# A change to a kernel

A Trainium2 kernel in raw Bass. Each change is traced through the code before it is run; then its result is given, and at the end why.

## The inputs

From the reference program:

~~~python
D_MODEL = 1024
BATCH = 1
SEQ = 512
DEPTH = 2
N_A_LAYERS = DEPTH // 2
N_B_LAYERS = DEPTH - N_A_LAYERS
D_FF = ((8 * D_MODEL // 3 + 255) // 256) * 256
N_FFN_PER_LAYER = 2
POOL_WINDOWS = (2, 4, 8, 16)
POOL_GROUPS = len(POOL_WINDOWS)
POOL_GROUP_DIM = D_MODEL // POOL_GROUPS
ATTN_GROUPS = ((128, 1), (512, 4), (2048, 16))
N_ATTN_GROUPS = len(ATTN_GROUPS)
HEAD_DIM = 64
HEADS_PER_GROUP = D_MODEL // (2 * HEAD_DIM)
QKV_WIDTH = N_ATTN_GROUPS * HEADS_PER_GROUP * HEAD_DIM
O_WIDTH = HEADS_PER_GROUP * HEAD_DIM
ROPE_THETA = 10000.0
N_NORMS_PER_LAYER = 6
RMS_EPS = 1e-6
NEG_BIG = -1e30
CTX_LEN = 256
GRID_W = 64
N_MIXERS = 4
GROUP_W = D_MODEL // N_MIXERS
D_MIX = GROUP_W * N_MIXERS
HG_DK = 64
HG_DV = 64
HG_HEADS = GROUP_W // HG_DV
HG_CHUNK = 64
GA_HEADS = GROUP_W // HEAD_DIM
GA_KV = GA_HEADS // 2
DF_V = 64
DF_QK = DF_V // 2
DF_HEADS = GROUP_W // DF_V
WN_HEADS = GROUP_W // HEAD_DIM
WN_KV = WN_HEADS // 2
WINDOW = 128
Q_BLOCK = 128
LN_EPS = 1e-5
def setup_inputs(seed=0):
    out = dict(first_inputs(seed))
    for name, value in second_inputs(seed + 1).items():
        if name != "x":
            out[name + "_2"] = value
    return out
def setup_inputs(seed=0):
    import zlib
    import numpy as np
    out = dict(_drawn_inputs(seed))
    spreads = {}
    factors = {'ctx_2': 8.0,
     'c_ctx_2': 4.564,
     'b_ada_2': 7.286,
     'hg_lb_logits_2': 8.0,
     'hg_norm_g_2': 8.0,
     'ga_q_norm_g_2': 8.0,
     'ga_k_norm_g_2': 8.0,
     'df_lambda_2': 8.0,
     'df_subln_g_2': 8.0,
     'wn_sink_2': 8.0}
    for name, (base, spread) in spreads.items():
        noise = np.random.default_rng([zlib.crc32(name.encode()), seed]).standard_normal(out[name].shape)
        drawn = base * np.exp(spread * noise) if base else spread * noise
        out[name] = __import__('jax').numpy.asarray(drawn.astype(out[name].dtype))
    for name, factor in factors.items():
        out[name] = (out[name] * factor).astype(out[name].dtype)
    return out
~~~

## The kernel

This version passes the check below. Parts that the changes do not touch are left out, as marked.

~~~python
import math
from contextlib import ExitStack, nullcontext
import numpy as np
import concourse.bass as bass
from concourse import mybir
from concourse.alu_op_type import AluOpType as ALU
F32 = mybir.dt.float32
F32R = mybir.dt.float32r
BF16 = mybir.dt.bfloat16
I32 = mybir.dt.int32
ACT = mybir.ActivationFunctionType
AX = mybir.AxisListType
P = 128
D = 1024
KC = D // P
SEQ, CTX = 512, 256
TOK = SEQ + CTX
# ... lines 18 to 22 left out
NEG = -1e30
HEAD = 64
# ... lines 25 to 36 left out
FOUR = 4 * P
# ... lines 38 to 44 left out
PAR_AT, _at = {}, 0
for _n, _w in PAR_WIDTHS.items():
    PAR_AT[_n] = _at
    _at += _w
NPAR = _at
# ... lines 50 to 57 left out
MASKS = ("ident", "g0diag", "g0prev", "g1diag", "g1off", "g2diag", "g2off", "wprev", "wnext", "blk32")
# ... lines 59 to 70 left out
        first = (d // 32) % 2 == 0
# ... lines 72 to 83 left out
        first = ((p // h) % 2 == 0)[:, None]
# ... lines 85 to 88 left out
    bias = lambda ok: np.where(ok, 0.0, NEG)
# ... lines 90 to 97 left out
    masks = np.concatenate([m[n] for n in MASKS], 1)
# ... lines 99 to 105 left out
ATTENDS = (("global", 0), ("global", 1), ("diff", 0), ("diff", 1), ("window", 0), ("window", 1))
FIRST_TILES = ("kq", "q", "qk", "qk", "qk", "q")
LATER_TILES = ("vg", "g", "vg", "vg", "vg", "g")
ATTEND_FILLS = [[(w, a) for w in LATER_TILES[a]] + [(w, a + 1) for w in "".join(FIRST_TILES[a + 1:a + 2])] for a in range(len(ATTENDS))]
ATTEND_TILES = [(w, 0) for w in FIRST_TILES[0]] + [t for f in ATTEND_FILLS for t in f]
Q_AT = (5, 6, 7, 6, 7, "e0")
K_AT = (4, 4, 5, "e0", "e1", "e1")
# ... lines 113 to 116 left out
        for part in FF_PARTS:
# ... lines 118 to 131 left out
        for hp in range(A_HEADS // 2):
# ... lines 133 to 140 left out
        for hp in range(2):
            for c in (0, 22, 4, 2, 6):
                w(c + hp)
        for what, a in ATTEND_TILES:
# ... lines 145 to 158 left out
    for layer in range(DEPTH):
# ... lines 160 to 166 left out
    at = lambda b: [LOADED[first + 4 * b + j] for j in range(4)]
    b = 0
    while b < blocks:
        e, step = b + 1, None
# ... lines 171 to 202 left out
def lay_out_parameters(a):
    fm = lambda v: v.reshape(-1, P).T
    both = lambda v: np.concatenate([v, v], 1).T
    every = lambda v: np.broadcast_to(v.reshape(1, -1), (P, v.size))
    cc = np.stack([a["c_2"][0], a["c_ctx_2"]]).reshape(2, KC, P).transpose(2, 1, 0).reshape(P, -1)
    parts = {
# ... lines 209 to 216 left out
    units = []
# ... lines 218 to 224 left out
def score_units(a, layer):
    kind, units = ATTENDS[a][0], []
    for i in range(NQ if layer < DEPTH - 1 else LQ):
        runs, masks = [(0, 0, SEQ), (SEQ, SEQ, CTX)], []
        if i >= LQ:
            runs = [(0, SEQ, CTX)]
        elif kind == "window":
            near = [j for j in range(i - 1, i + 2) if 0 <= j < LQ]
            runs = [(0, SEQ, CTX)]
            for b, j in enumerate(near):
                at = CTX + b * P
                if runs[-1][1] + runs[-1][2] == j * P and at % 512:
                    runs[-1] = (*runs[-1][:2], runs[-1][2] + P)
                else:
                    runs.append((at, j * P, P))
                if j != i:
                    masks.append((at, "wprev" if j < i else "wnext"))
        n = sum(r[2] for r in runs)
        if kind == "diff":
            for h in range(2):
                units.append(dict(i=i, lanes=[(HEAD * h + HEAD // 2 * m, HEAD // 2, h) for m in range(2)], runs=runs, masks=masks, n=n))
        else:
            units.append(dict(i=i, lanes=[(HEAD * h, HEAD, h) for h in range(2)], runs=runs, masks=masks, n=n))
    return units
def value_groups(a, layer):
    kind, groups = ATTENDS[a][0], []
    for j in (LQ, LQ + 1):
        groups.append(dict(j=j, q0=0, n=SEQ, masks=[]))
    for j in range(LQ):
        lo, hi = (max(j - 1, 0), min(j + 2, LQ)) if kind == "window" else (0, LQ)
        masks = [((i - lo) * P, "wnext" if i > j else "wprev") for i in range(lo, hi) if i != j and kind == "window"]
        groups.append(dict(j=j, q0=lo * P, n=(hi - lo) * P, masks=masks))
    if layer < DEPTH - 1:
# ... lines 258 to 275 stand in the diff
    def take(self, name, k=1):
        at = self.n.get(name, 0)
        self.n[name] = at + k
        return at
    def at(self, name):
        return self.n.get(name, 0)
# ... lines 282 to 286 left out
def build(nc, wts, par, con, tab, masks, levels, pos, x, ctx_in, out, scratch, stop=None):
    ctx = ExitStack()
    with ctx:
# ... lines 290 to 303 left out
        lrow = sb("lrow", [P, TOK], F32R)
        ones_r = sb("ones_r", [P, P], F32R)
# ... lines 306 to 309 left out
        pr = sb("pr", [P, NPAR])
# ... lines 311 to 314 left out
        ps = ctx.enter_context(nc.psum_tensor("ps", [P, 8, 512], F32))
        ada_all = ada[:, :, :, :].rearrange("p l m s -> p (l m) s")
        def col(name, i=0, n=1):
# ... lines 318 to 323 left out
        eps_c, ln_eps_c, one_c = sm[:, 0:1], sm[:, 1:2], sm[:, 2:3]
# ... lines 325 to 369 left out
        scores_full, negm_ready, scores_done = sem("scores_full"), sem("negm_ready"), sem("scores_done")
        parts_ready, t0_ready, sq2_ready, head_rstd = sem("parts_ready"), sem("t0_ready"), sem("sq2_ready"), sem("head_rstd")
        fv_ready, v_ready, aux_full, aux_done = sem("fv_ready"), sem("v_ready"), sem("aux_full"), sem("aux_done")
        gate_in, gate_ready = sem("gate_in"), sem("gate_ready")
        den_given, sink_ready, sink_added, lnd_ready = sem("den_given"), sem("sink_ready"), sem("sink_added"), sem("lnd_ready")
        lcol_ready, lt_full, lrow_ready = sem("lcol_ready"), sem("lt_full"), sem("lrow_ready")
        st_full, exp_done, v_used, o_free = sem("st_full"), sem("exp_done"), sem("v_used"), sem("o_free")
        osq_ready, orms_full, orms_ready = sem("osq_ready"), sem("orms_full"), sem("orms_ready")
        block = ctx.enter_context(nc.Block())
        def runs(n):
            return [(0, SEQ), (SEQ, CTX)] if n == TOK else [(0, n)]
        flat = ps[:, :, :].rearrange("p b n -> p (b n)")
        def banks(b, n):
            return flat[:, b * 512:b * 512 + n]
# ... lines 384 to 386 left out
        for layer in range(DEPTH):
            PHASES += [("ada", layer), ("scan", layer, 0), ("scan", layer, 1), ("attend", layer), ("mix", layer)]
        PHASES = PHASES[:stop]
        H_TOTAL = KC * (1 + sum(p[0] in ("ffn", "pool", "dilated", "mix") for p in PHASES))
        t0, ta, tbuf = area(0, TOK), area(TOK, SEQ), area(TOK + SEQ, SEQ)
        sq2 = area(TOK, TOK)
        fv2, v2, nlv, sg2, lcol = (area(TOK + 1024 + i * TOK, TOK) for i in range(5))
        pring = [area(6 * TOK + 1024 + i * SEQ, SEQ) for i in range(8)]
# ... lines 395 to 401 stand in the diff
        levels_of = [area(SX + i * LEVELS * P, LEVELS * P) for i in range(2)]
        SX += 2 * LEVELS * P
        qi = [area(SX + i * P, P) for i in range(3)]
        kd = [area(SX + (3 + i) * P, P) for i in range(2)]
# ... lines 406 to 420 left out
        def parts_of(at):
            if at == "e0":
                return ex[:, 0, :], ex[:, 1, :]
            if at == "e1":
                return ex[:, 2, :], ex[:, 3, :]
            return ahk(at, TOK), alk(at, TOK)
        def scale_of(kind):
            return (HEAD // 2 if kind == "diff" else HEAD) ** -0.5
        def out_tiles(layer):
            return NQ if layer < DEPTH - 1 else LQ
# ... lines 431 to 456 left out
        def groups(unit):
# ... lines 458 to 469 left out
        def far_products(way):
            out_ = []
            for l, s0, q0, n in ((6, 0, 64, 64), (5, 0, 32, 32), (5, 64, 96, 32)):
                if way:
                    s0, q0 = q0, s0
# ... lines 475 to 480 left out
        def x_parts(layer=None):
# ... lines 482 to 516 left out
        def _(pool):
            c = Tally()
            def remainder(n):
                pool.wait_ge(hi_done, n + 1)
                pool.tensor_tensor(wl[:, n % SPLIT, :], raw[:, LOADED[n] % RAW, :], wh[:, n % SPLIT, :].bitcast(F32),
                                   ALU.subtract).then_inc(lo_done, 1)
            def remainders(upto):
                n0 = c.at("tile")
                blocks = (upto - n0) // 4
                for b, times, _ in even_runs(n0, blocks):
                    with turns(pool, times) as i:
                        for j in range(4):
                            n = n0 + 4 * b + j
                            pool.wait_ge(hi_done, i * 4 + (n + 1))
                            pool.tensor_tensor(wl[:, n % SPLIT, :], raw[:, LOADED[n] % RAW, :], wh[:, n % SPLIT, :].bitcast(F32),
                                               ALU.subtract).then_inc(lo_done, 1)
# ... lines 533 to 552 left out
            def low_parts(parts, ready):
                for src, hi, lo in parts:
                    pool.wait_ge(part_hi, c.take("part") + 1)
                    pool.tensor_tensor(lo, src, hi.bitcast(F32), ALU.subtract).then_inc(ready, 1)
# ... lines 557 to 569 left out
        def _(act):
            c = Tally()
            def own(ins):
                c.take("own")
                ins.then_inc(act_own, 1)
                act.wait_ge(act_own, c.at("own"))
# ... lines 576 to 665 left out
            def attend_dilated(scale):
# ... lines 667 to 672 left out
                def evacuate(i):
                    for b, blocks in enumerate(groups(units[i])):
                        c.take("group")
                        if b % 2 == 0:
                            act.wait_ge(pt_full, c.at("group"))
                            if i >= 2:
                                act.wait_ge(o_full, u0 + i - 1)
                            n = len(blocks) * P
                            act.activation(pt[i % 2][:, blocks[0] * P:blocks[0] * P + n],
                                           ps[:, (c.at("group") - 1) % 2, 0:n], ACT.Copy).then_inc(pt_act, 1)
                for i, u in enumerate(units):
                    n = len(u["blocks"]) * P
                    act.wait_ge(neg_ready, u0 + i + 1)
                    if i >= len(p):
                        act.wait_ge(pt_full, ends[i - len(p)])
                    act.activation(p[i % len(p)][:, 0:n], slot(i, u), ACT.Exp, bias=neg1[:, i % 2:i % 2 + 1],
                                   scale=scale, accum_out=den[:, i % 3:i % 3 + 1]).then_inc(p_ready, 1)
# ... lines 690 to 724 left out
            def decays(s, t, way, layer):
# ... lines 726 to 730 left out
                last = t * P + (P - 1 if way == 0 else 0)
# ... lines 732 to 777 left out
            def head_square(a, what, n_tok):
                act.wait_ge(t0_ready, c.take("t0") + 1)
                act.activation(sq2[:, 0:n_tok], t0[:, 0:n_tok], ACT.Square).then_inc(sq2_ready, 1)
            def head_rstd_of(n, n_tok):
# ... lines 782 to 784 left out
                act.activation(b, b, ACT.Exp, scale=-0.5).then_inc(head_rstd, 1)
# ... lines 786 to 789 left out
            def fill_end(a, layer, what, n):
                if what == "v":
                    c.take("aux")
                elif ATTENDS[a][0] == "global" and what in "kq":
# ... lines 794 to 804 stand in the diff
                        gate_silu(n_tok)
                    elif ATTENDS[a][0] == "global" and what in "kq":
# ... lines 807 to 859 stand in the diff
                for k in range(KC):
                    get(d2a, "d2a")
                    if k >= 2:
                        get(p2a, "p2a")
                    n_tok = out_tiles(layer) * P
                    give(act.activation(lnsq(k)[:, 0:n_tok], hc[:, k, 0:n_tok], ACT.Square), a2p, "a2p")
                get(p2a, "p2a", 2)
                b = banks(6, n_tok)
                own(act.activation(b, b, ACT.Ln, bias=ln_eps_c, scale=1.0 / D))
# ... lines 869 to 883 left out
        def _(pe):
# ... lines 885 to 940 left out
            def turn_ada():
                pe.wait_ge(ada_taken, c.at("ada group") + 1)
# ... lines 943 to 1027 left out
                def scores(i):
                    u = units[i]
                    if i >= 2:
                        pe.wait_ge(p_ready, u0 + i - 1)
                    if i >= 1 and over(u) and over(units[i - 1]):
                        pe.wait_ge(p_ready, u0 + i)
                    for b, n in key_runs(i, u):
                        g, j, _ = u["blocks"][b]
                        masked = [a for a in range(b, b + n) if u["blocks"][a][2] is not None]
                        out_ = slot(i, u)[:, b * P:(b + n) * P]
                        ins = pe.matmul(out_, q(u, g), k(u, g, j, n), start=True, stop=not masked, skip_group_check=True)
                        for a in masked:
                            ins = pe.matmul(slot(i, u)[:, a * P:(a + 1) * P], mask("ident"), mask(u["blocks"][a][2]),
                                            start=False, stop=a == masked[-1], skip_group_check=True)
                    ins.then_inc(s_full, 1)
# ... lines 1043 to 1056 left out
                def values(i, last_group):
                    u = units[i]
                    for s, count in evacuated[last_group - len(groups(u)):last_group]:
                        pe.wait_ge(pt_act if s == "pt_act" else pt_dve, count)
                    if i >= 1:
                        pe.wait_ge(o_taken, u0 + i)
                    n = len(u["blocks"])
                    for b, (g, j, m) in enumerate(u["blocks"]):
                        ins = pe.matmul(o_psum, pt[i % 2][:, b * P:(b + 1) * P], v(u, g, j), start=b == 0, stop=b == n - 1)
                    ins.then_inc(o_full, 1)
# ... lines 1067 to 1159 left out
            def step(s, t, full):
                pe.wait_ge(kdt_ready, s + 1)
                pe.wait_ge(state_ready, s + c.at("way"))
                if full:
# ... lines 1164 to 1167 left out
                    for h in range(2):
                        vv = sv[:, t * P + h * HEAD:t * P + (h + 1) * HEAD]
# ... lines 1170 to 1195 left out
            def half_tile(n, n_tok, part):
                cols = runs(n_tok)
# ... lines 1198 to 1201 left out
            def fill_end(a, layer, what, n):
                if what == "v":
                    pe.wait_ge(fv_ready, c.take("fv") + 1)
                    for i in range(NQ):
                        ins = pe.transpose(flat[:, (2 * (n % 2)) * 512 + i * P:(2 * (n % 2)) * 512 + (i + 1) * P], fv2[:, i * P:(i + 1) * P], ident)
                    c.take("aux")
                    ins.then_inc(aux_full, 1)
                elif ATTENDS[a][0] == "global" and what in "kq":
                    pe.wait_ge(sq2_ready, c.take("sq2") + 1)
                    for b, (at, w) in enumerate(runs(tokens(what, layer))):
                        ins = pe.matmul(ps[:, 2 * (n % 2) + b, 0:w], const("blk"), sq2[:, at:at + w], start=True, stop=True)
                    c.take("aux")
                    ins.then_inc(aux_full, 1)
            def add_mask(lanes, name, last):
                for out_ in lanes:
                    ins = pe.matmul(out_, mask("ident"), mask(name), start=False, stop=last, skip_group_check=True)
# ... lines 1218 to 1322 stand in the diff
                n_tok = out_tiles(layer) * P
                y_hi = lambda k, run: ah[:, k * TOK + run[0]:k * TOK + run[0] + run[1]]
                y_lo = lambda k, run: al[:, k * TOK + run[0]:k * TOK + run[0] + run[1]]
                for m in range(KC):
                    wide(y_hi, y_lo, n_tok)
                for k in range(KC):
                    get(d2p, "d2p")
                    for b, (at, w) in enumerate(runs(n_tok)):
# ... lines 1331 to 1343 left out
        def _(dve):
            c = Tally()
            def own(ins):
                c.take("own")
                ins.then_inc(dve_own, 1)
                dve.wait_ge(dve_own, c.at("own"))
# ... lines 1350 to 1392 left out
            def down_loop(first, with_ada=False):
                n0 = c.take("tile", KC)
                with dve.Fori(0, KC // 4) as i:
# ... lines 1396 to 1404 left out
                    if with_ada:
# ... lines 1406 to 1408 left out
                        dve.tensor_copy(rows, ps[0:2, 6, :]).then_inc(ada_taken, 1)
# ... lines 1410 to 1412 left out
            def ffn_phase(layer, i):
                x_from_h(norm_gain(layer, 4 * i))
                for number, part in enumerate(FF_PARTS):
                    n0 = c.take("tile", 2 * part)
                    s0, o0, a0 = c.take("sil", part), c.take("own", part), c.take("a", part)
                    with dve.Fori(0, part // 2) as it:
                        for j in range(2):
# ... lines 1420 to 1427 left out
                            dve.tensor_tensor(lo, tt[:, j, :], hi.bitcast(F32), ALU.subtract).then_inc(a_ready, 1)
# ... lines 1429 to 1720 left out
            def fill_take(a, layer, what):
                kind, n_tok = ATTENDS[a][0], tokens(what, layer)
                n = tile()
                src = banks(2 * (n % 2), n_tok)
                if what == "v":
                    took(dve.tensor_copy(fv2[:, 0:n_tok], src), n)
                    dve.sem_inc(fv_ready, 1)
                elif what == "g":
                    took(dve.tensor_copy(sg2[:, 0:n_tok], src), n)
                    dve.sem_inc(gate_in, 1)
                elif kind == "global":
                    took(dve.tensor_copy(t0[:, 0:n_tok], src), n)
                    dve.sem_inc(t0_ready, 1)
                else:
                    hi, lo = parts_of((Q_AT if what == "q" else K_AT)[a])
                    z = 2 * SEQ if kind == "diff" else 0
                    if n_tok > SEQ:
                        own(dve.tensor_copy(hi[:, SEQ:n_tok], src[:, SEQ:n_tok]))
                        dve.tensor_tensor(lo[:, SEQ:n_tok], src[:, SEQ:n_tok], hi[:, SEQ:n_tok].bitcast(F32), ALU.subtract)
                    dve.stream_shuffle(tbuf, src[:, 0:SEQ], [i ^ (8 if kind == "diff" else 16) for i in range(32)])
                    took(dve.tensor_tensor(ta, src[:, 0:SEQ], tb[:, z:z + SEQ], ALU.mult), n)
                return n
            def fill_end(a, layer, what, n):
                kind, n_tok = ATTENDS[a][0], tokens(what, layer)
                if what == "g":
                    return
                if what == "v":
# ... lines 1748 to 1752 left out
                    dve.sem_inc(v_ready, 1)
# ... lines 1754 to 1756 left out
                if kind == "global":
# ... lines 1758 to 1762 left out
                    if n_tok > SEQ:
                        own(dve.tensor_copy(hi[:, SEQ:n_tok], t0[:, SEQ:n_tok]))
                        dve.tensor_tensor(lo[:, SEQ:n_tok], t0[:, SEQ:n_tok], hi[:, SEQ:n_tok].bitcast(F32), ALU.subtract)
# ... lines 1766 to 1768 left out
                own(dve.tensor_tensor(ta, ta, tbuf, ALU.add))
                own(dve.tensor_copy(hi[:, 0:SEQ], ta))
                c.take("parts")
                dve.tensor_tensor(lo[:, 0:SEQ], ta, hi[:, 0:SEQ].bitcast(F32), ALU.subtract).then_inc(parts_ready, 1)
# ... lines 1773 to 1820 stand in the diff
                    own(dve.tensor_copy(hcol[:, 0:cols], nr))
                    lanes_ = 4 if kind == "diff" else 2
                    to = lcol[:, 0:out_tiles(layer) * P].rearrange("p (i a w) -> p i a w", a=lanes_, w=P // lanes_)
# ... lines 1824 to 1834 stand in the diff
                        dve.wait_ge(orms_ready, c.take("orms") + 1)
                        own(dve.scalar_tensor_tensor(t, t, col("dfg", layer), banks(2, n_q), ALU.mult, ALU.mult))
                    own(dve.tensor_tensor(t, banks(0, n_q), t, ALU.mult))
# ... lines 1838 to 1843 stand in the diff
                    t = area((4 + m % 2) * TOK, TOK)
                    take_wide(t, n)
                    for s, (at, w) in enumerate(((0, SEQ), (SEQ, n - SEQ))):
                        if w:
# ... lines 1848 to 1851 left out
                for k in range(KC):
                    hv = hc[:, k, :][:, 0:n]
                    c.take("d2a")
                    dve.scalar_tensor_tensor(hv, banks(4, n), -1.0 / D, hv, ALU.mult, ALU.add).then_inc(d2a, 1)
# ... lines 1856 to 1880 left out
def lay_out(inputs):
    a = {k: np.asarray(v) for k, v in inputs.items()}
    con, masks, levels = constants()
# ... lines 1884 to 1894 left out
def program(nc, arrays, stop=None):
    args = []
    for name in _PROGRAM_INPUTS:
        v = arrays[name]
        args.append(nc.dram_tensor(name + "_dram", v.shape, mybir.dt.from_np(v.dtype), kind="ExternalInput").ap())
# ... lines 1900 to 1910 left out
~~~

## The check

Each version is built for the chip and then run in the instruction-level simulator with its race detector on. The run must end, and the outputs must be finite and agree with the reference within bounds. A version can fail by a data race, a semaphore race, a deadlock, NaN or inf, wrong values, a read of memory that it has not written, or a refusal by the build. The simulator fills memory that was never written with NaN and refuses most reads of bytes that still belong to an earlier tile. The race detector takes semaphore waits and drains, with what follows from them, as order. Queue order serves between TensorE's matmuls and transposes, except in the row-tile case below; on another engine it does not order a compute instruction's write after an earlier compute instruction's read, whatever the distance. It also counts as data races, when nothing orders them, two engines on one PSUM bank and 32-partition quadrant, reads included; two matmuls from different row tiles of one tiling mode into one bank and quadrant; and two Pool instructions in which different Q7 cores both read or both write the same 16 partitions, the cores being counted from each operand's start partition. A wait on an engine's compute instruction covers its earlier compute instructions. Most reads of SBUF or PSUM bytes last written under another tensor's name are refused, padding included.

## Change 1, to the kernel above

~~~diff
--- before.py
+++ after.py
@@ -258,18 +258,42 @@
         for j in (LQ, LQ + 1):
             groups.append(dict(j=j, q0=SEQ, n=CTX, masks=[]))
     w = HEAD // 2 if kind == "diff" else HEAD
-    for g in groups:
-        g["lanes"] = [(HEAD * h + at, w, h, m) for h in range(2) for m, at in enumerate(range(0, HEAD, w))]
-    return groups
-def attend_order(units, fills):
+    out = [dict(g, m=m, lanes=[(HEAD * h + at, w, h) for h in range(2)]) for g in groups for m, at in enumerate(range(0, HEAD, w))]
+    for i, g in enumerate(out):
+        mine = [k for k, o in enumerate(out) if (o["q0"] == SEQ) == (g["q0"] == SEQ)]
+        g["first"], g["last"] = i == mine[0], i == mine[-1]
+    return out
+def between(scores, fills):
     halves = [("half", t, part) for t in fills for part in range(2)]
     spread, out, done = max(len(halves) - 2, 0), [], 0
-    for u in range(len(units)):
-        out.append(("scores", u))
-        while done < -(-(u + 1) * spread // len(units)):
+    for u, one in enumerate(scores):
+        while done < -(-(u + 1) * spread // len(scores)):
             out.append(halves[done])
             done += 1
+        out += [one, ("exps", *one[1:])]
     return out + halves[done:]
+def attend_steps(layer):
+    steps = [("half", (w, 0), part) for w in FIRST_TILES[0] for part in range(2)]
+    scores = [("scores", 0, u) for u in range(len(score_units(0, layer)))]
+    steps += [scores[0], ("exps", 0, 0)] + between(scores[1:], ATTEND_FILLS[0]) + [("rows", 0)]
+    for a in range(len(ATTENDS)):
+        last = a == len(ATTENDS) - 1
+        scores = [] if last else [("scores", a + 1, u) for u in range(len(score_units(a + 1, layer)))]
+        n, late = len(value_groups(a, layer)), []
+        steps.append(("begin", a))
+        for i in range(n):
+            steps += [("group", a, i)] + late
+            late = []
+            if scores and i % 2 and i < n - 1:
+                steps.append(scores.pop(0))
+                late = [("exps", *steps[-1][1:])]
+        if scores:
+            steps.append(scores.pop(0))
+            late = [("exps", *steps[-1][1:])]
+        steps += [("end", a)] + late
+        if not last:
+            steps += between(scores, ATTEND_FILLS[a + 1]) + [("rows", a + 1)]
+    return steps
 class Tally:
     def __init__(self):
         self.n = {}
@@ -395,7 +419,11 @@
         osq = area(6 * TOK + 1024, TOK)
         fv1 = area(4608, SEQ)
         negm, den2, lnd, nrow, esink = (st[:, i, :] for i in range(5))
-        ST_BANKS = (4, 5, 6, 7, 2, 3)
+        LAST = len(ATTENDS) - 1
+        def weight_bank(a, i, lane):
+            return ((2, 4, 6)[i % 3] if a == LAST else 2) + lane
+        def rounds(a):
+            return 3 if a == LAST else 1
         sq_q, sz, sk, sv, sg, so, sz2 = (area(i * TOK, TOK) for i in range(7))
         se, sw = area(7 * TOK, TOK), area(8 * TOK, TOK)
         SX = 7 * TOK
@@ -794,11 +822,14 @@
                     head_rstd_of(n, tokens(what, layer))
             def attend_phase(layer):
                 pending = []
-                def half(what, a, part):
-                    if pending:
+                def fill_ends():
+                    while pending:
                         fill_end(*pending.pop())
+                def half(fill, part):
+                    fill_ends()
                     if part == 0:
                         return
+                    what, a = fill
                     n = tile()
                     n_tok = tokens(what, layer)
                     if what == "g":
@@ -807,53 +838,58 @@
                         head_square(a, what, n_tok)
                     if what != "g":
                         pending.append((a, layer, what, n))
-                for what, a in ATTEND_TILES[0:len(FIRST_TILES[0])]:
-                    half(what, a, 0)
-                    half(what, a, 1)
-                while pending:
-                    fill_end(*pending.pop())
-                for a, (kind, hp) in enumerate(ATTENDS):
-                    units, scale = score_units(a, layer), scale_of(kind)
-                    u0 = c.at("scores")
-                    for step, *at in attend_order(units, ATTEND_FILLS[a]):
-                        if step == "half":
-                            half(*at[0], at[1])
-                            continue
-                        u = units[at[0]]
-                        act.wait_ge(negm_ready, c.take("scores") + 1)
-                        for lane in range(2):
-                            z, b = 2 * at[0] + lane, banks(4 + 2 * lane, u["n"])
-                            ins = act.activation(b, b, ACT.Exp, bias=negm[:, z:z + 1], scale=scale, accum_out=den2[:, z:z + 1])
-                        ins.then_inc(scores_done, 1)
-                        if pending:
-                            fill_end(*pending.pop())
-                    cols = 2 * len(units)
-                    act.wait_ge(scores_done, u0 + len(units))
-                    if kind == "window":
+                def exps(a, i):
+                    u, scale = score_units(a, layer)[i], scale_of(ATTENDS[a][0])
+                    act.wait_ge(negm_ready, c.take("scores") + 1)
+                    for lane in range(2):
+                        z, b = 2 * i + lane, banks(4 + 2 * lane, u["n"])
+                        ins = act.activation(b, b, ACT.Exp, bias=negm[:, z:z + 1], scale=scale, accum_out=den2[:, z:z + 1])
+                    ins.then_inc(scores_done, 1)
+                    fill_ends()
+                def rows(a):
+                    cols = 2 * len(score_units(a, layer))
+                    act.wait_ge(scores_done, c.at("scores"))
+                    if ATTENDS[a][0] == "window":
                         own(act.activation(esink[:, 0:cols], esink[:, 0:cols], ACT.Exp))
                         act.sem_inc(sink_ready, 1)
                         act.wait_ge(sink_added, c.take("sink") + 1)
                     act.activation(lnd[:, 0:cols], den2[:, 0:cols], ACT.Ln).then_inc(lnd_ready, 1)
-                    if pending:
-                        fill_end(*pending.pop())
+                    fill_ends()
                     n_q = out_tiles(layer) * P
                     act.wait_ge(lt_full, c.take("lt") + 1)
                     act.activation(lrow[:, 0:n_q], banks(4, n_q), ACT.Copy).then_inc(lrow_ready, 1)
-                    for g in value_groups(a, layer):
-                        for lane in g["lanes"]:
-                            t = c.take("item")
-                            act.wait_ge(st_full, t + 1)
-                            if t >= len(pring):
-                                act.wait_ge(v_used, t - len(pring) + 1)
-                            act.activation(pring[t % len(pring)][:, 0:g["n"]], ps[:, ST_BANKS[t % len(ST_BANKS)], 0:g["n"]],
-                                           ACT.Exp, scale=scale).then_inc(exp_done, 1)
-                    if kind == "diff":
-                        act.wait_ge(v_used, c.at("item"))
-                        act.activation(osq[:, 0:n_q], banks(0, n_q), ACT.Square).then_inc(osq_ready, 1)
-                        act.wait_ge(orms_full, c.take("orms") + 1)
-                        b = banks(2, n_q)
-                        own(act.activation(b, b, ACT.Ln, bias=eps_c, scale=1.0 / HEAD))
-                        act.activation(b, b, ACT.Exp, scale=-0.5).then_inc(orms_ready, 1)
+                def items(a, i):
+                    g, scale = value_groups(a, layer)[i], scale_of(ATTENDS[a][0])
+                    for lane in range(2):
+                        t = c.take("item")
+                        act.wait_ge(st_full, t + 1)
+                        if t >= len(pring):
+                            act.wait_ge(v_used, t - len(pring) + 1)
+                        act.activation(pring[t % len(pring)][:, 0:g["n"]], ps[:, weight_bank(a, i, lane), 0:g["n"]],
+                                       ACT.Exp, scale=scale).then_inc(exp_done, 1)
+                def end(a):
+                    if ATTENDS[a][0] != "diff":
+                        return
+                    n_q = out_tiles(layer) * P
+                    act.wait_ge(v_used, c.at("item"))
+                    act.activation(osq[:, 0:n_q], banks(0, n_q), ACT.Square).then_inc(osq_ready, 1)
+                    act.wait_ge(orms_full, c.take("orms") + 1)
+                    b = banks(2, n_q)
+                    own(act.activation(b, b, ACT.Ln, bias=eps_c, scale=1.0 / HEAD))
+                    act.activation(b, b, ACT.Exp, scale=-0.5).then_inc(orms_ready, 1)
+                for step, *at in attend_steps(layer):
+                    if step == "half":
+                        half(*at)
+                    elif step == "exps":
+                        exps(*at)
+                    elif step == "rows":
+                        rows(*at)
+                    elif step == "begin":
+                        items(at[0], 0)
+                    elif step == "group" and at[1] + 1 < len(value_groups(at[0], layer)):
+                        items(at[0], at[1] + 1)
+                    elif step == "end":
+                        end(*at)
             def mix(layer):
                 for m in range(KC):
                     tile()
@@ -1218,105 +1254,106 @@
                 return ins
             def attend_phase(layer):
                 pending = []
-                def half(what, a, part):
+                def fill_ends():
+                    while pending:
+                        fill_end(*pending.pop())
+                def half(fill, part):
+                    what, a = fill
                     n = c.at("tile")
                     if part == 0:
                         pe.wait_ge(lo_done, n + 1)
                         pe.wait_ge(taken, n + 3)
                         pe.wait_ge(aux_done, c.at("aux"))
+                        pe.wait_ge(exp_done, c.at("item"))
+                        pe.wait_ge(o_free, c.at("ended"))
                     half_tile(n, tokens(what, layer), part)
-                    if pending:
-                        fill_end(*pending.pop())
+                    fill_ends()
                     if part:
                         c.take("tile")
                         pending.append((a, layer, what, n))
-                for what, a in ATTEND_TILES[0:len(FIRST_TILES[0])]:
-                    half(what, a, 0)
-                    half(what, a, 1)
-                while pending:
-                    fill_end(*pending.pop())
-                for a, (kind, hp) in enumerate(ATTENDS):
+                def scores(a, i):
                     (qh, ql), (kh, kl) = parts_of(Q_AT[a]), parts_of(K_AT[a])
-                    units = score_units(a, layer)
-                    c.take("parts", len(FIRST_TILES[a]))
-                    pe.wait_ge(parts_ready, c.at("parts"))
-                    pe.wait_ge(exp_done, c.at("item"))
-                    filled = False
-                    for step, *at in attend_order(units, ATTEND_FILLS[a]):
-                        if step == "half":
-                            if not filled and a:
-                                pe.wait_ge(o_free, c.at("phase"))
-                            filled = True
-                            half(*at[0], at[1])
-                            continue
-                        u = units[at[0]]
-                        pe.wait_ge(scores_done, c.take("scores"))
-                        outs = [lambda col, n, lane=lane: flat[:, (4 + 2 * lane) * 512 + col:(4 + 2 * lane) * 512 + col + n] for lane in range(2)]
-                        for col_, tok, n in u["runs"]:
-                            for number, (x_, y_) in enumerate(((qh, kh), (qh, kl), (ql, kh))):
-                                for lane, (r0, w, h) in enumerate(u["lanes"]):
-                                    ins = pe.matmul(outs[lane](col_, n), x_[r0:r0 + w, u["i"] * P:(u["i"] + 1) * P], y_[r0:r0 + w, tok:tok + n],
-                                                    start=number == 0 and col_ % 512 == 0, stop=number == 2 and not u["masks"], skip_group_check=True)
-                        for number, (col_, name) in enumerate(u["masks"]):
-                            ins = add_mask([outs[lane](col_, P) for lane in range(2)], name, number == len(u["masks"]) - 1)
-                        ins.then_inc(scores_full, 1)
-                        if pending:
-                            fill_end(*pending.pop())
-                    if pending:
-                        fill_end(*pending.pop())
-                    c.take("phase")
-                    pe.wait_ge(lcol_ready, c.at("phase"))
+                    u = score_units(a, layer)[i]
+                    if i == 0:
+                        c.take("parts", len(FIRST_TILES[a]))
+                        pe.wait_ge(parts_ready, c.at("parts"))
+                        pe.wait_ge(lrow_ready, c.at("rows"))
+                        if a == 0:
+                            pe.wait_ge(exp_done, c.at("item"))
+                    pe.wait_ge(scores_done, c.take("scores"))
+                    outs = [lambda col, n, lane=lane: flat[:, (4 + 2 * lane) * 512 + col:(4 + 2 * lane) * 512 + col + n] for lane in range(2)]
+                    for col_, tok, n in u["runs"]:
+                        for number, (x_, y_) in enumerate(((qh, kh), (qh, kl), (ql, kh))):
+                            for lane, (r0, w, h) in enumerate(u["lanes"]):
+                                ins = pe.matmul(outs[lane](col_, n), x_[r0:r0 + w, u["i"] * P:(u["i"] + 1) * P], y_[r0:r0 + w, tok:tok + n],
+                                                start=number == 0 and col_ % 512 == 0, stop=number == 2 and not u["masks"], skip_group_check=True)
+                    for number, (col_, name) in enumerate(u["masks"]):
+                        ins = add_mask([outs[lane](col_, P) for lane in range(2)], name, number == len(u["masks"]) - 1)
+                    ins.then_inc(scores_full, 1)
+                    fill_ends()
+                def rows(a):
+                    fill_ends()
+                    pe.wait_ge(lcol_ready, c.take("rows") + 1)
                     for i in range(out_tiles(layer)):
                         ins = pe.transpose(flat[:, 4 * 512 + i * P:4 * 512 + (i + 1) * P], lcol[:, i * P:(i + 1) * P], ident)
                     ins.then_inc(lt_full, 1)
-                    pe.wait_ge(lrow_ready, c.at("phase"))
+                def begin(a):
+                    pe.wait_ge(lrow_ready, c.at("rows"))
                     settle()
                     pe.wait_ge(aux_done, c.at("aux"))
-                    pe.wait_ge(v_ready, sum(w == "v" for w, of in ATTEND_TILES if of <= a) + layer * sum(w == "v" for w, of in ATTEND_TILES))
-                    groups_ = value_groups(a, layer)
-                    lanes_ = len(groups_[0]["lanes"])
-                    t0_ = c.take("item", lanes_ * len(groups_))
-                    def weights(i):
-                        g = groups_[i]
-                        t = [t0_ + i * lanes_ + lane for lane in range(lanes_)]
-                        outs = [ps[:, ST_BANKS[x_ % len(ST_BANKS)], 0:g["n"]] for x_ in t]
-                        q = slice(g["q0"], g["q0"] + g["n"])
-                        key = slice(g["j"] * P, (g["j"] + 1) * P)
-                        for number, (x_, y_) in enumerate(((kh, qh), (kl, qh), (kh, ql), (None, None))):
-                            for lane, (r0, w, h, m) in enumerate(g["lanes"]):
-                                if number == 0 and t[lane] >= len(ST_BANKS):
-                                    pe.wait_ge(exp_done, t[lane] - len(ST_BANKS) + 1)
-                                r = slice(r0, r0 + w)
-                                stat, mov = (ones_r[r, :], lrow[r, q]) if x_ is None else (x_[r, key], y_[r, q])
-                                ins = pe.matmul(outs[lane], stat, mov, start=number == 0, stop=number == 3 and not g["masks"], skip_group_check=True)
-                                if number == 3 and not g["masks"]:
-                                    ins.then_inc(st_full, 1)
-                        for number, (at_, name) in enumerate(g["masks"]):
-                            ins = add_mask([o_[:, at_:at_ + P] for o_ in outs], name, number == len(g["masks"]) - 1)
-                        if g["masks"]:
-                            ins.then_inc(st_full, lanes_)
-                    def values(i):
-                        g = groups_[i]
-                        first = i == 0 or g["q0"] != groups_[i - 1]["q0"] and g["q0"] == SEQ
-                        last = i == len(groups_) - 1 or groups_[i + 1]["q0"] == SEQ and g["q0"] != SEQ
-                        for lane, (r0, w, h, m) in enumerate(g["lanes"]):
-                            t = t0_ + i * lanes_ + lane
-                            pe.wait_ge(exp_done, t + 1)
-                            vv = (nlv if m else v2)[:, g["j"] * P + HEAD * h:g["j"] * P + HEAD * (h + 1)]
-                            pe.matmul(flat[HEAD * h:HEAD * (h + 1), g["q0"]:g["q0"] + g["n"]], vv, pring[t % len(pring)][:, 0:g["n"]],
-                                      start=first and m == 0, stop=last, skip_group_check=True).then_inc(v_used, 1)
-                    ahead = 2 if lanes_ == 2 else 1
-                    for i in range(min(ahead, len(groups_))):
-                        weights(i)
-                    for i in range(len(groups_)):
-                        if i + ahead < len(groups_):
-                            weights(i + ahead)
-                        values(i)
-                    if kind == "diff":
+                    c.take("v", sum(w == "v" for w, of in ATTEND_TILES if of == a))
+                    pe.wait_ge(v_ready, c.at("v"))
+                    weights(a, 0)
+                def weights(a, i):
+                    (qh, ql), (kh, kl) = parts_of(Q_AT[a]), parts_of(K_AT[a])
+                    g = value_groups(a, layer)[i]
+                    c.take("item", 2)
+                    if i >= rounds(a):
+                        pe.wait_ge(exp_done, c.at("item") - 2 * rounds(a))
+                    outs = [ps[:, weight_bank(a, i, lane), 0:g["n"]] for lane in range(2)]
+                    q = slice(g["q0"], g["q0"] + g["n"])
+                    key = slice(g["j"] * P, (g["j"] + 1) * P)
+                    for number, (x_, y_) in enumerate(((kh, qh), (kl, qh), (kh, ql), (None, None))):
+                        for lane, (r0, w, h) in enumerate(g["lanes"]):
+                            r = slice(r0, r0 + w)
+                            stat, mov = (ones_r[r, :], lrow[r, q]) if x_ is None else (x_[r, key], y_[r, q])
+                            ins = pe.matmul(outs[lane], stat, mov, start=number == 0, stop=number == 3 and not g["masks"], skip_group_check=True)
+                            if number == 3 and not g["masks"]:
+                                ins.then_inc(st_full, 1)
+                    for number, (at_, name) in enumerate(g["masks"]):
+                        ins = add_mask([o_[:, at_:at_ + P] for o_ in outs], name, number == len(g["masks"]) - 1)
+                    if g["masks"]:
+                        ins.then_inc(st_full, 2)
+                def values(a, i):
+                    g = value_groups(a, layer)[i]
+                    for lane, (r0, w, h) in enumerate(g["lanes"]):
+                        t = c.take("value")
+                        pe.wait_ge(exp_done, t + 1)
+                        vv = (nlv if g["m"] else v2)[:, g["j"] * P + HEAD * h:g["j"] * P + HEAD * (h + 1)]
+                        pe.matmul(flat[HEAD * h:HEAD * (h + 1), g["q0"]:g["q0"] + g["n"]], vv, pring[t % len(pring)][:, 0:g["n"]],
+                                  start=g["first"], stop=g["last"], skip_group_check=True).then_inc(v_used, 1)
+                def end(a):
+                    c.take("ended")
+                    if ATTENDS[a][0] == "diff":
                         pe.wait_ge(osq_ready, c.take("osq") + 1)
                         for b, (at_, w) in enumerate(runs(out_tiles(layer) * P)):
                             ins = pe.matmul(ps[:, 2 + b, 0:w], const("blk"), osq[:, at_:at_ + w], start=True, stop=True)
                         ins.then_inc(orms_full, 1)
+                for step, *at in attend_steps(layer):
+                    if step == "half":
+                        half(*at)
+                    elif step == "scores":
+                        scores(*at)
+                    elif step == "rows":
+                        rows(*at)
+                    elif step == "begin":
+                        begin(*at)
+                    elif step == "group":
+                        if at[1] + 1 < len(value_groups(at[0], layer)):
+                            weights(at[0], at[1] + 1)
+                        values(*at)
+                    elif step == "end":
+                        end(*at)
             def mix(layer):
                 wait_a(KC)
                 settle()
@@ -1773,48 +1810,40 @@
                 dve.wait_ge(parts_ready, c.at("parts"))
             def attend_phase(layer):
                 pending = []
-                def half(what, a, part):
-                    if pending:
+                def fill_ends():
+                    while pending:
                         fill_end(*pending.pop())
+                def half(fill, part):
+                    fill_ends()
                     if part:
-                        n = fill_take(a, layer, what)
-                        pending.append((a, layer, what, n))
-                for what, a in ATTEND_TILES[0:len(FIRST_TILES[0])]:
-                    half(what, a, 0)
-                    half(what, a, 1)
-                while pending:
-                    fill_end(*pending.pop())
-                for a, (kind, hp) in enumerate(ATTENDS):
-                    units, scale = score_units(a, layer), scale_of(kind)
-                    u0 = c.at("scores")
-                    for step, *at in attend_order(units, ATTEND_FILLS[a]):
-                        if step == "half":
-                            half(*at[0], at[1])
-                            continue
-                        u, z = units[at[0]], 2 * at[0]
-                        dve.wait_ge(scores_full, c.take("scores") + 1)
-                        both = flat[:, 4 * 512:8 * 512].rearrange("p (a n) -> p a n", a=2)[:, :, 0:u["n"]]
-                        m2 = negm[:, z:z + 2]
-                        own(dve.tensor_reduce(m2, both, AX.X, ALU.max))
-                        if kind == "window":
-                            sinks = pr[:, PAR_AT["sink"] + layer * 4 + hp:PAR_AT["sink"] + layer * 4 + hp + 3:2]
-                            own(dve.scalar_tensor_tensor(m2, m2, scale, sinks, ALU.mult, ALU.max))
-                            own(dve.tensor_tensor(esink[:, z:z + 2], sinks, m2, ALU.subtract))
-                            ins = dve.tensor_scalar(m2, m2, -1.0, None, ALU.mult)
-                        else:
-                            ins = dve.tensor_scalar(m2, m2, -scale, None, ALU.mult)
-                        ins.then_inc(negm_ready, 1)
-                        if pending:
-                            fill_end(*pending.pop())
-                    cols = 2 * len(units)
+                        what, a = fill
+                        pending.append((a, layer, what, fill_take(a, layer, what)))
+                def scores(a, i):
+                    kind, hp = ATTENDS[a]
+                    u, scale, z = score_units(a, layer)[i], scale_of(kind), 2 * i
+                    dve.wait_ge(scores_full, c.take("scores") + 1)
+                    both = flat[:, 4 * 512:8 * 512].rearrange("p (a n) -> p a n", a=2)[:, :, 0:u["n"]]
+                    m2 = negm[:, z:z + 2]
+                    own(dve.tensor_reduce(m2, both, AX.X, ALU.max))
+                    if kind == "window":
+                        sinks = pr[:, PAR_AT["sink"] + layer * 4 + hp:PAR_AT["sink"] + layer * 4 + hp + 3:2]
+                        own(dve.scalar_tensor_tensor(m2, m2, scale, sinks, ALU.mult, ALU.max))
+                        own(dve.tensor_tensor(esink[:, z:z + 2], sinks, m2, ALU.subtract))
+                        ins = dve.tensor_scalar(m2, m2, -1.0, None, ALU.mult)
+                    else:
+                        ins = dve.tensor_scalar(m2, m2, -scale, None, ALU.mult)
+                    ins.then_inc(negm_ready, 1)
+                    fill_ends()
+                def rows(a):
+                    kind, scale = ATTENDS[a][0], scale_of(ATTENDS[a][0])
+                    cols = 2 * len(score_units(a, layer))
                     if kind == "window":
                         dve.wait_ge(sink_ready, c.take("sink") + 1)
                         own(dve.tensor_tensor(den2[:, 0:cols], den2[:, 0:cols], esink[:, 0:cols], ALU.add))
                         dve.sem_inc(sink_added, 1)
                     if a in (0, 4):
                         own(dve.memset(lcol, 0.0))
-                    c.take("phase")
-                    dve.wait_ge(lnd_ready, c.at("phase"))
+                    dve.wait_ge(lnd_ready, c.take("rows") + 1)
                     nr = nrow[:, 0:cols]
                     own(dve.tensor_tensor(nr, negm[:, 0:cols], lnd[:, 0:cols], ALU.subtract))
                     own(dve.tensor_scalar(nr, nr, 1.0 / scale, None, ALU.mult))
@@ -1824,11 +1853,12 @@
                     of = lambda v: v.rearrange("p (i a) -> p i a", a=lanes_)
                     dve.tensor_copy(to[:, :, :, 0], of(hcol[:, 0:cols].bitcast(F32)))
                     dve.tensor_tensor(to[:, :, :, 1], of(nr), of(hcol[:, 0:cols].bitcast(F32)), ALU.subtract).then_inc(lcol_ready, 1)
-                    if pending:
-                        fill_end(*pending.pop())
+                    fill_ends()
+                def end(a):
+                    kind, hp = ATTENDS[a]
                     n_q = out_tiles(layer) * P
                     dve.wait_ge(gate_ready, c.take("gate") + 1)
-                    c.take("item", sum(len(g["lanes"]) for g in value_groups(a, layer)))
+                    c.take("item", 2 * len(value_groups(a, layer)))
                     dve.wait_ge(v_used, c.at("item"))
                     t = sg2[:, 0:n_q]
                     if kind == "diff":
@@ -1838,6 +1868,15 @@
                     dve.sem_inc(o_free, 1)
                     y = 2 * ["scan", "global", "diff", "window"].index(kind) + hp
                     split(t, ahk(y, TOK)[:, 0:n_q], alk(y, TOK)[:, 0:n_q], a_ready, "a")
+                for step, *at in attend_steps(layer):
+                    if step == "half":
+                        half(*at)
+                    elif step == "scores":
+                        scores(*at)
+                    elif step == "rows":
+                        rows(*at)
+                    elif step == "end":
+                        end(*at)
             def mix(layer):
                 n = out_tiles(layer) * P
                 for m in range(KC):
~~~

### Trace

1. The hunks in order.
- `value_groups`: a group is now one (g, m) pair with two lanes, carrying `m`, `first` and `last`.
- `attend_order` becomes `between` plus `attend_steps(layer)`, one step list walked by ACT, PE and DVE.
- `ST_BANKS` is replaced by `weight_bank`/`rounds`: banks 2,3, or 2..7 for the last attend.
- ACT `attend_phase`: split into `half`, `exps`, `rows`, `items`, `end`. It touches `scores_done`, `lnd_ready`, `lrow_ready`, `exp_done`, `osq_ready`, `orms_ready`.
- PE `attend_phase`: `half`, `scores`, `rows`, `begin`, `weights`, `values`, `end`. It waits on `parts_ready`, `exp_done`, `o_free`, `lrow_ready`, `v_ready`.
- DVE `attend_phase`: `half`, `scores`, `rows`, `end`. It touches `negm_ready`, `lcol_ready`, `o_free`.
- Removed on all three engines: `while pending: fill_end(*pending.pop())` after the first tiles.

2. Value groups. For global, `range(0, 64, 64)` gives m=0 only; for diff, m=0 at row 0 and m=1 at row 32 of each head. In layer 0 a global attend has 2+4+2 = 8 groups, diff has 16. For group 0 (`j=LQ, q0=0, n=SEQ`) `first` is true, and the first start covers bank 0 on the quadrants of each head. The `q0 == SEQ` class starts bank 1 separately. Item numbers advance by 2 per group on PE and ACT, and DVE takes `2 * len(value_groups(a, layer))`; the counts agree.

3. Weight banks. Does group 1 overwrite bank 2 before group 0's Exp has run? For a<5, `rounds` is 1. At i=1 of the very first phase `c.take("item", 2)` makes the count 4 and `pe.wait_ge(exp_done, c.at("item") - 2 * rounds(a))` waits for 2, both items of group 0. In diff, rows 0/64 alternate with rows 32/96 in banks 2 and 3, a row-tile conflict by the Trainium skill's PSUM page if left unordered. The same wait puts an ACT completion between them. For a=5, i=3 returns to banks 2,3 with count 8 and waits for 2. The last group waits on the one three before it. Banks 4..7 at i=1,2 have been released by the `lrow_ready` wait in `begin`.

4. Early scores of a+1 in banks 4..7. `scores(a + 1, 0)` waits `lrow_ready` at `c.at("rows")`, so ACT's copy from banks 4,5 is complete. Their q parts, and their k parts where these are new, come from `ATTEND_FILLS[a]`, which precedes `rows(a)`. For a=0 the groups use Q at 5 and K at 4, while attend 1 reads Q at 6 and K at 4; `end(0)` writes slot 2. For a=2 the groups use 7 and 5 while attend 3 reads 6 and e0; `end(2)` writes 4, last read by attend 1. No overlap.

5. Single-copy statistics. `den2` written by `exps(1, 0)` could meet ACT's own Ln read in `rows(0)`. The Exp waits `negm_ready`, raised by DVE after it waited `lnd_ready`, so the read is complete. `negm` is rewritten by DVE only after `own(...)` on `nr`. Ordered.

6. Middle-loop cycle check, i=3 of a global attend. PE: weights(4), values(3), scores u, weights(5), values(4). ACT: items(4), items(5), exps u. items(5) needs weights(5), which needs items(4) only; scores u needs exps u-1, which ACT ran earlier. No cycle there. `pring` has 8 slots and ACT runs at most a few items ahead.

7. Next, the removed drains. The question is where the last first tile's `fill_end` now runs. `FIRST_TILES[0]` is "kq", so the list begins: half (k,0) part 0, part 1, half (q,0) part 0, part 1, `("scores", 0, 0)`, `("exps", 0, 0)`. The old code drained `pending` before any score; the list has no such step.

8. PE by hand. Half k part 1 appends k. Half q part 0 runs `half_tile` and then `fill_ends()`, which does k. Half q part 1 calls `fill_ends()` on an empty list and then appends q. `scores(0, 0)`: `c.take("parts", len(FIRST_TILES[a]))` adds 2, then `pe.wait_ge(parts_ready, c.at("parts"))`. Its `fill_ends()` stands only after `ins.then_inc(scores_full, 1)`. So PE's `fill_end` for q, the `blk` matmul that raises `aux_full`, lies behind the wait.

9. DVE by hand. Half k part 1 takes k. Half q part 0 runs `fill_ends()`, finishing k with `.then_inc(parts_ready, 1)`: the first of the two. Half q part 1 takes q through `dve.sem_inc(t0_ready, 1)` and appends it. Next comes `scores(0, 0)`, which opens with `dve.wait_ge(scores_full, c.take("scores") + 1)`, and its `fill_ends()` is the last line. The second `parts_ready` increment, at the end of `fill_end` for q, lies behind that wait.

10. Could anything else supply the second increment? `fill_take` for the q tile of a global attend raises `taken` and `t0_ready`, not `parts_ready`; the printed source of the q parts is DVE's `fill_end`. ACT does the square at half q part 1, then `exps(0, 0)` waits `negm_ready`, which DVE raises only after `scores_full`; ACT's `fill_ends()` follows that wait. Some uses of `parts_ready` may sit in unprinted lines, but the old code paired a take of 2 with two finished tiles, so no spare increment is due. Pool has no attend step that could add one.

11. The circle: PE waits for `parts_ready` one short; DVE owes it but waits for `scores_full`; PE owes that after its wait. ACT waits on `negm_ready` from DVE. Even if one engine passed, PE's q sum and ACT's q rstd sit behind their own score waits. Later attends are spared: `rows` on PE calls `fill_ends()` before its wait on `lcol_ready`, while DVE's `rows` raises `lcol_ready` before its own `fill_ends()`.

12. Other places: `half` waits `o_free` at `c.at("ended")` and `exp_done` at `c.at("item")`, so fills into banks 0..3 follow the end of the previous attend. `osq` over `pring` is written after `v_used` reaches all items.

13. Forecast: the stop at the first score unit of layer 0 is certain on every schedule and comes ahead of everything the change adds. A hang is expected, with PE on `parts_ready`, DVE on `scores_full` and ACT on `negm_ready`.

Verdict before the run: it deadlocks (chance of passing: 4 in 100).

### Result

The version deadlocked.

~~~text
DeadlockException: Deadlock detected!
simulate(): machine quiescent with 19 timeline(s) still parked — deadlock:
  core 0 I-14500: parked on SemWait { wait: SyncWait { sync_type: semaphore, id: 155, ant_name: Some("parts_ready"), wait_mode: sem_ge_imm, wait_value: Some(2), wait_reg: None }, receive_overhead_ns: 12 }
  core 0 I-1738: parked on SemWait { wait: SyncWait { sync_type: semaphore, id: 106, ant_name: Some("hi_done"), wait_mode: sem_ge_reg, wait_value: None, wait_reg: Some("Pool_tmp_1735") }, receive_overhead_ns: 35 }
  core 0 I-25131: parked on SemWait { wait: SyncWait { sync_type: semaphore, id: 152, ant_name: Some("scores_full"), wait_mode: sem_ge_imm, wait_value: Some(1), wait_reg: None }, receive_overhead_ns: 7 }
  core 0 I-27395: parked on SemWait { wait: SyncWait { sync_type: semaphore, id: 107, ant_name: Some("lo_done"), wait_mode: sem_ge_reg, wait_value: None, wait_reg: Some("SP_tmp_853") }, receive_overhead_ns: 0 }
  core 0 I-4121: parked on SemWait { wait: SyncWait { sync_type: semaphore, id: 153, ant_name: Some("negm_ready"), wait_mode: sem_ge_imm, wait_value: Some(1), wait_reg: None }, receive_overhead_ns: 8 }
[cut]
~~~

## Trying a fix

Steps 7 to 11 found it: PE is parked on `parts_ready` 2, DVE on `scores_full` 1 and ACT on `negm_ready` 1. A repair must finish the q tile on all three engines before each one's first score wait, since DVE's part needs ACT's `head_rstd`, which needs PE's `aux_full`.

~~~diff
--- before.py
+++ after.py
@@ -840,4 +840,6 @@
                         pending.append((a, layer, what, n))
                 def exps(a, i):
+                    if i == 0:
+                        fill_ends()
                     u, scale = score_units(a, layer)[i], scale_of(ATTENDS[a][0])
                     act.wait_ge(negm_ready, c.take("scores") + 1)
@@ -1276,4 +1278,5 @@
                     u = score_units(a, layer)[i]
                     if i == 0:
+                        fill_ends()
                         c.take("parts", len(FIRST_TILES[a]))
                         pe.wait_ge(parts_ready, c.at("parts"))
@@ -1821,4 +1824,6 @@
                 def scores(a, i):
                     kind, hp = ATTENDS[a]
+                    if i == 0:
+                        fill_ends()
                     u, scale, z = score_units(a, layer)[i], scale_of(kind), 2 * i
                     dve.wait_ge(scores_full, c.take("scores") + 1)
~~~

ACT now passes `head_rstd` and PE `aux_full` before their first score waits, so DVE can raise the second `parts_ready`. For later attends the first score follows `rows`, where each engine has emptied `pending`, so the added calls do nothing and counts stay. The risk is a fault the hang hid: the new interleaving of weights and scores, reused statistics, or a left-out line such as an overlapping area. The recounted banks, slots and tallies agree, so a pass is likelier than not. Chance of passing: 76 in 100.

The patched version passed the check.

The pass confirms that finishing q before the first score wait ends the hang; it shows nothing beyond the check, and the version was not run on a chip. The patch cures the fault and keeps the whole step list. It gives up no overlap for later attends, where `rows` has already emptied `pending`. A separate step before `scores[0]`, handled on the three engines, should serve too. That DVE's part waits for `head_rstd`, and ACT's for `aux_full`, rests on left-out lines; the placing of the fix on all three engines leans on it. No hunk was tested alone.

## Why change 1 failed

A wait for a count can be met only if the deferred work that raises the count is not itself behind that wait, directly or through another engine. The printed program order gives this rule. The removed `while pending: fill_end(*pending.pop())` after the first tiles kept the q tile's deferred work ahead of the first score's waits on ACT, PE and DVE.

A chip would hang as well (not run): the printed code gives no other source, and the Trainium skill's page on hangs lists unsatisfiable semaphore waits as a cause.

The trace in hindsight. The forecast was right. Steps 7 to 11 decided it, and the message shows the three parked waits that step 13 named. Step 3's count of 8 and wait for 2 at a=5 hold only if counted from that attend's first item, because the "item" tally runs on from the earlier attends; the distance of 6 is right. Step 10 allowed for uses of `parts_ready` in left-out lines; the park at 2 settles that nothing else supplied the increment. Step 2's count of 8 groups rests on `LQ`, whose definition is left out. The patched version's pass agrees with steps 3 to 6 and with step 12 for the later attends, which the failing run never reached; the patch leaves those accesses alone.

To carry over. When a change merges per-engine loops into one step list, check each removed drain of a deferred queue: list what is still pending on every engine at the first step whose wait counts that deferred work, and see whether its increment lies behind that step.
